# A change to a kernel

A Trainium2 kernel in raw Bass for eight cores. Each change is traced through the code before it is run; then its result is given, and at the end why.

## The inputs

From the reference program:

~~~python
D_MODEL = 4096
BATCH = 2
SEQ = 4096
DEPTH = 1
N_BRANCHES = 2
POOL_WIDTH = D_MODEL // 2
CONV_WIDTH = D_MODEL // 2
POOL_WINDOWS = (2, 4, 8, 16)
N_POOL_GROUPS = len(POOL_WINDOWS)
POOL_GROUP_DIM = POOL_WIDTH // N_POOL_GROUPS
CONV_K = 3
NORM_EPS = 1e-6
SPLIT_SIZES = (POOL_WIDTH, POOL_WIDTH, CONV_WIDTH, CONV_WIDTH, CONV_WIDTH, CONV_WIDTH,
               N_BRANCHES * D_MODEL)
PROJ_WIDTH = sum(SPLIT_SIZES)
SPLIT_POINTS = tuple(int(v) for v in np.cumsum(SPLIT_SIZES)[:-1])
def setup_inputs(seed: int = 0) -> dict:
    key = jax.random.key(seed)
    ks = jax.random.split(key, 11)
    d = D_MODEL
    x = jax.random.normal(ks[0], (BATCH, SEQ, d), jnp.float32)
    norm_w = 1.0 + 0.02 * jax.random.normal(ks[1], (DEPTH, d), jnp.float32)
    w_in = jax.random.normal(ks[2], (DEPTH, d, PROJ_WIDTH), jnp.float32) * d ** -0.5
    pool_w = jax.random.normal(ks[3], (DEPTH, N_POOL_GROUPS, POOL_GROUP_DIM, POOL_GROUP_DIM), jnp.float32) * POOL_GROUP_DIM ** -0.5
    pool_scale = 1.0 + 0.1 * jax.random.normal(ks[4], (DEPTH, POOL_WIDTH), jnp.float32)
    conv_w = jax.random.normal(ks[5], (DEPTH, CONV_K, CONV_WIDTH), jnp.float32) * CONV_K ** -0.5
    conv_b = 0.02 * jax.random.normal(ks[6], (DEPTH, CONV_WIDTH), jnp.float32)
    gate_b = 0.02 * jax.random.normal(ks[7], (DEPTH, N_BRANCHES, d), jnp.float32)
    w_branch = jax.random.normal(ks[8], (DEPTH, N_BRANCHES, POOL_WIDTH, d), jnp.float32) * POOL_WIDTH ** -0.5
    w_out = jax.random.normal(ks[9], (DEPTH, d, d), jnp.float32) * d ** -0.5
    final_norm_w = 1.0 + 0.02 * jax.random.normal(ks[10], (d,), jnp.float32)
    return {"x": x, "norm_w": norm_w, "w_in": w_in, "pool_w": pool_w,
            "pool_scale": pool_scale, "conv_w": conv_w, "conv_b": conv_b,
            "gate_b": gate_b, "w_branch": w_branch, "w_out": w_out,
            "final_norm_w": final_norm_w}
~~~

## The kernel

This version passes the check below. Parts that the changes do not touch are left out, as marked.

~~~python
import contextlib
import numpy as np
import concourse.bass as bass
import concourse.mybir as mybir
from concourse.bass_utils import run_bass_kernel_spmd
F32 = mybir.dt.float32
BF16 = mybir.dt.bfloat16
AF = mybir.ActivationFunctionType
ALU = mybir.AluOpType
NCORES = 8
D = 4096
TH = 512
T = 2 * TH
HALO = 16
TU = HALO + T
EPS = 1e-6
WINDOWS = (2, 4, 8, 16)
PC_NORMW = 0
# ... lines 19 to 21 left out
PC_CW2 = 80
PC_CB = 96
PC_GB0 = 112
PC_GB1 = 144
PC_FNW = 176
# ... lines 27 to 38 stand in the diff
            + [(0, 14), (0, 15), (1, 14), (1, 15)])
GROUPS += [("br", _n) for _n in range(32)]
NB = len(GROUPS)
GROUPS += [("wl", _n) for _n in range(3)] + [("wh", _n) for _n in range(3)] + [("wo", _n) for _n in range(3, 16)]
# ... lines 43 to 49 stand in the diff
    PLACE.append(_next)
    _turns[_next] += 1
    TURN.append(_turns[_next])
    BEFORE.append(max((_last[_q] for _q in range(_next, _next + _size) if _last[_q] is not None), default=None))
    for _q in range(_next, _next + _size):
        _last[_q] = _g
    _next = (_next + _size) % 4
# ... lines 57 to 61 left out
for _n in range(8):
    LEVELS_BEFORE.append(LEVELS_BEFORE[-1] + 2 * (_n // 2 + 1))
WIN_PAIRS = [g for g in GROUPS[:NA] if g[0] not in ("gl", "gh")] + [("gt", _n) for _n in (29, 30, 31)]
WIN_INDEX = {g: n for n, g in enumerate(WIN_PAIRS)}
WSLOT = 2048
RAW = {"22": 0, "21": 1, "12": 2, "11": 3}
RAW_ORDER = ("22", "21", "12", "11")
def has_halo(g):
    return GROUPS[g][0] in HALO_KINDS
def build_program():
    nc = bass.Bass("TRN2", target_bir_lowering=False)
    x_d = nc.dram_tensor("x", [16, 128, 4 * TH], F32, kind="ExternalInput").ap()
    xh_d = nc.dram_tensor("xh", [128, 32 * HALO], F32, kind="ExternalInput").ap()
    prm_d = nc.dram_tensor("prm", [128, NPRM], F32, kind="ExternalInput").ap()
# ... lines 76 to 81 stand in the diff
    ys_d = nc.dram_tensor("ys_hold", [NT, 128, 16 * TH], BF16).ap()
    gate_d = nc.dram_tensor("gate_hold", [32, 128, 4 * TH], F32).ap()
    mg_d = nc.dram_tensor("mg_hold", [NT, 128, 16 * TH], BF16).ap()
    xn_d = nc.dram_tensor("xn_hold", [16, 128, 4 * TH], F32).ap()
    es = contextlib.ExitStack()
    with es:
        def sbuf(name, cols, dt):
            return es.enter_context(nc.sbuf_tensor(name, [128, cols], dt))
        AREA = 16 * NT * TH // 2
        WCOLS = 2 * TU
        BIG = sbuf("BIG", AREA + 2 * WCOLS, F32)
        WR = sbuf("WR", 11 * WSLOT, BF16)
        SV = sbuf("SV", 7 * TH, F32)
        PL = sbuf("PL", 8 * TH, BF16)
        STG = sbuf("STG", NT * TH, BF16)
        PW = sbuf("PW", 2048, BF16)
        prm = sbuf("prm_sb", NPRM, F32)
        pos = sbuf("pos_sb", 16, F32)
        invc = sbuf("invc", 4 * 16, F32)
        hh = sbuf("hh", 32 * HALO, BF16)
        tmp16 = sbuf("tmp16", 2 * 16, F32)
        hc = sbuf("hc", 32, F32)
        ps = [es.enter_context(nc.psum_tensor(f"ps{i}", [128, 512], F32)) for i in range(8)]
        def semaphore(name):
# ... lines 106 to 124 stand in the diff
            "cv_made y_tap1 y_tap0 y_gated conv_y conv_tiles")
        gh_made, xl_made, g_mul, m_raw, m_tiles = semaphores("gh_made xl_made g_mul m_raw m_tiles")
        xn_made, facc_made, fmean_made, frs_made, fin_made = semaphores("xn_made facc_made fmean_made frs_made fin_made")
# ... lines 128 to 134 stand in the diff
        hi_in = [semaphore(f"hi{i}") for i in range(NT)]
        xr_in = [semaphore(f"xr{i}") for i in range(3)]
        xn_out = [semaphore(f"xo{i}") for i in range(3)]
        out_done = semaphore("out_done")
        block = es.enter_context(nc.Block())
        BIGb = BIG[:, :].bitcast(BF16)
        TILES = BIGb[:, 0:16 * NT * TH].rearrange("q (p t c) -> q p t c", p=16, t=NT)
        WA = BIG[:, AREA:AREA + WCOLS]
        WB = BIG[:, AREA + WCOLS:AREA + 2 * WCOLS]
        PLf = PL[:, :].bitcast(F32)
        STGf = STG[:, :].bitcast(F32)
        PWf = PW[:, :].bitcast(F32)
        ones = PWf[:, 0:128]
# ... lines 148 to 151 left out
        def tile(p, t):
            return BIGb[:, (p * NT + t) * TH:(p * NT + t + 1) * TH]
        def stg(t):
            return STG[:, t * TH:(t + 1) * TH]
        def raw(g, which, cols):
            at = (4 * (PLACE[g] // 2) + RAW[which]) * WSLOT + PLACE[g] % 2 * 1024
            return WR[:, at:at + cols]
        def shared(i, cols):
            return WR[:, (8 + i) * WSLOT:(8 + i) * WSLOT + cols]
        def wcols(g):
            return 1024 if GROUPS[g][0] in HALF_KINDS else 2048
# ... lines 163 to 170 left out
        def pcol(c):
            return prm[:, c:c + 1]
        def chunk(area, ch):
            return area[:, ch * T:(ch + 1) * T]
        def quadrant(area, th, ch):
            return area[:, ch * T + th * TH:ch * T + (th + 1) * TH]
# ... lines 177 to 185 stand in the diff
        def gate_quadrant(n, th, ch):
            if n % 4 == 0:
                return PIECES[2 * ch + th]
            return quadrant(GATE_BUF[n % 4], th, ch)
        def gate_loaded(n):
            return (32 if n % 4 == 0 else 16) * (n // 4 + 1)
        XR = [WA, WB, PLf]
        def dest(g, th, ch):
# ... lines 194 to 198 left out
            if kind in ("bc", "zc"):
                return quadrant(WA, th, ch)
            if kind in ("gt", "gl"):
                return quadrant(gate_area(n), th, ch)
            return {(0, 0): D2, (0, 1): S3[g % 2], (1, 0): S4[g % 2], (1, 1): S1[g % 2]}[th, ch]
        def pool_chunk(n, ch):
            return 4 * (n // 2) + n % 2 + 2 * ch
# ... lines 206 to 213 stand in the diff
                if kind == "zp":
                    t.wait_ge(pool_y, 4 * (n + 1))
# ... lines 216 to 223 stand in the diff
                    t.wait_ge(lo_in[m], 32)
                elif kind == "wh":
                    t.wait_ge(hi_in[m], 32)
            def operand(g, m, k):
                kind, n = GROUPS[g]
                upper = kind in ("gh", "wh") or kind == "br" and BRANCHES[n][0] == 1
                return tile(8 * upper + k, m)
            def product(g, m, name, fresh, halo=None):
# ... lines 232 to 234 left out
                ins = None
                for k in range(K):
                    if GROUPS[g][0] == "wh" and k == K - 1 and m == M3:
                        t.wait_ge(m_tiles, 16)
                    if halo is not None:
                        which, ch, first, made = halo
                        hk = k + 16 * (which[0] == "2")
                        h = t.matmul(halo_bank(g)[:, ch * HALO:(ch + 1) * HALO],
                                     raw(g, which, 2048)[:, k * 128:(k + 1) * 128], hh[:, hk * HALO:(hk + 1) * HALO],
                                     start=first and k == 0, stop=not first and k == K - 1)
                        if made is not None and k == K - 1:
                            h.then_inc(made, 1)
                    ins = t.matmul(bank(g, name)[:, 0:TH], w[:, k * 128:(k + 1) * 128], operand(g, m, k),
                                   start=fresh and k == 0, stop=k == K - 1, skip_group_check=not fresh)
                ins.then_inc(pe_prod, 1)
# ... lines 250 to 265 stand in the diff
                        t.wait_ge(hb_copied, HALOS_BEFORE[g])
                    for which in RAW_ORDER:
                        loaded(g, which)
                elif g >= 1 and has_halo(g - 1):
# ... lines 270 to 294 left out
                if kind == "zp":
                    t.wait_ge(pw_in, 16 * (n // 2 + 1))
                    t.wait_ge(pl_fixed, 4 * (n // 2 + 1))
                    for i, name in enumerate("BCDA"):
                        ch, th = i // 2, i % 2
                        t.wait_ge({"A": c22_made, "B": d2_made, "C": c11_made, "D": c21_made}[name], g + 1)
                        col = (n % 2 + 2 * ch) * 512
                        for kc in range(4):
                            ins = t.matmul(bank(g, name)[:, 0:TH], PW[:, col + kc * 128:col + (kc + 1) * 128],
                                           PL[:, kc * T + th * TH:kc * T + (th + 1) * TH],
                                           start=kc == 0, stop=kc == 3)
                        ins.then_inc(pe_mix, 1)
            t.wait_ge(facc_made, 16 * 4)
            t.wait_ge(ones_set, 2)
            t.wait_ge(c22_made, NG)
            t.wait_ge(c11_made, NG)
            for th in range(2):
                ins = t.matmul(ps[th][:, 0:TH], ones, FACC[th], start=True, stop=True)
            ins.then_inc(pe_fsum, 1)
        SQ = [PLf[:, 0:T], PLf[:, T:2 * T]]
        XP = [BIG[:, p * 4 * TH:(p + 1) * 4 * TH] for p in range(16)]
        ACC = SV[:, 0:T]
        RSA = SV[:, 2 * TH:4 * TH]
        RSB = SV[:, 4 * TH:6 * TH]
        HX = STGf[:, 2 * TH:3 * TH]
# ... lines 320 to 325 stand in the diff
        FROOT = SV[:, 0:T]
# ... lines 327 to 332 stand in the diff
                    a.wait_ge(x_in[p], 16)
                if i == 0:
                    a.activation(out=ACC, in_=chunk(XP[p], ch), func=AF.Square).then_inc(x_squared, 1)
                    continue
# ... lines 337 to 352 stand in the diff
                if kind == "gh":
                    a.wait_ge(gh_made, 4 * (n - 28))
                elif kind == "br":
                    a.wait_ge(g_mul, 4 * (n + 1))
                elif kind == "wl":
                    a.wait_ge(xl_made, 4 * (n + 1))
                elif kind in ("wh", "wo"):
# ... lines 360 to 362 left out
            def functions(g):
                kind, n = GROUPS[g]
                if kind == "zp":
                    a.wait_ge(c22_made, g + 1)
                    for ch in range(2):
                        a.activation(out=chunk(WB, ch), in_=chunk(WB, ch), func=AF.Silu).then_inc(zp_silu, 1)
                elif kind == "cc":
                    a.wait_ge(cv_made, 6 * (n + 1))
                    for ch in range(2):
                        c = n + 8 * ch
                        a.activation(out=chunk(WB, ch), in_=padded(WA, ch)[:, HALO:TU], func=AF.Identity,
                                     bias=pcol(PC_CB + c), scale=pcol(PC_CW2 + c)).then_inc(y_scaled, 1)
                elif kind == "zc":
                    a.wait_ge(c22_made, g + 1)
                    for ch in range(2):
                        a.activation(out=chunk(WA, ch), in_=chunk(WA, ch), func=AF.Silu).then_inc(zc_silu, 1)
                elif kind in ("gt", "gh"):
                    br, m = GATES[n]
# ... lines 381 to 384 left out
                    for ch in range(2):
                        area = chunk(gate_area(n), ch)
                        a.activation(out=area, in_=area, func=AF.Sigmoid,
                                     bias=pcol((PC_GB0, PC_GB1)[br] + m + 16 * ch)).then_inc(gate_sig, 1)
                elif kind in ("wh", "wo"):
                    for i in range(4):
# ... lines 391 to 393 left out
                        src = quadrant(XR[n % 3], th, ch)
                        if k < 2:
                            a.activation(out=FACC[th], in_=src, func=AF.Square).then_inc(xn_squared, 1)
# ... lines 397 to 399 left out
                        a.activation(out=FSQ, in_=src, func=AF.Square).then_inc(xn_squared, 1)
            for g in range(NG):
                i = g % 2
                copies_free(g)
                a.wait_ge(pe_prod, NT * g + M3 + 1)
                a.activation(out=S3[i], in_=bank(g, "A")[:, 0:TH], func=AF.Copy).then_inc(s3_copied, 1)
                a.wait_ge(pe_prod, NT * g + M1 + 1)
                a.activation(out=S1[i], in_=bank(g, "C")[:, 0:TH], func=AF.Copy).then_inc(s1_copied, 1)
# ... lines 408 to 410 left out
                if has_halo(g):
                    if kind == "up" and n % 2:
                        a.wait_ge(pl_fixed, 2 * n)
                    elif kind == "up" and n:
                        a.wait_ge(conv_y, 4 * n)
                    elif kind == "uc" and n % 2 == 0:
                        a.wait_ge(pl_fixed, 2 * (n + 2))
                    elif kind == "uc":
                        a.wait_ge(conv_y, 4 * n)
                    elif kind == "cc" and n:
                        a.wait_ge(cv_made, 6 * n)
                    a.wait_ge(pe_halo, HALOS_BEFORE[g] + 1)
# ... lines 423 to 426 left out
                a.wait_ge(pe_prod, NT * g + M4 + 1)
                a.activation(out=S4[i], in_=bank(g, "D")[:, 0:TH], func=AF.Copy).then_inc(s4_copied, 1)
            functions(NG - 1)
            a.wait_ge(fmean_made, 2)
            a.activation(out=FROOT, in_=FRS, func=AF.Sqrt).then_inc(frs_root, 1)
        def vector_program(v):
            def add(out, in0, in1):
                return v.tensor_tensor(out=out, in0=in0, in1=in1, op=ALU.add)
# ... lines 435 to 438 left out
            def loaded(g, which):
                v.wait_ge(w_in[4 * PLACE[g] + RAW[which]], 16 * TURN[g])
            def sums_first(g):
# ... lines 442 to 446 left out
                if g:
                    v.wait_ge(pe_prod, NT * (g - 1) + M3 + 1)
                sub(shared(0, n), raw(g, "12", n), raw(g, "22", n)).then_inc(t3_made, 1)
                loaded(g, "11")
                if g:
                    v.wait_ge(pe_prod, NT * (g - 1) + M1 + 1)
                add(shared(1, n), raw(g, "11", n), raw(g, "22", n)).then_inc(t1_made, 1)
            def sum_t4(g):
                n = wcols(g)
                loaded(g, "21")
                if g:
                    v.wait_ge(pe_prod, NT * (g - 1) + M4 + 1)
                sub(shared(2, n), raw(g, "21", n), raw(g, "11", n)).then_inc(t4_made, 1)
            def sum_t7(g):
                n = wcols(g)
                if has_halo(g):
                    v.wait_ge(pe_h21, HALOS_BEFORE[g] + 1)
                add(raw(g, "21", n), raw(g, "21", n), raw(g, "22", n)).then_inc(t7_made, 1)
            def sum_t6(g):
                n = wcols(g)
                if has_halo(g):
                    v.wait_ge(pe_h12, HALOS_BEFORE[g] + 1)
                add(raw(g, "12", n), raw(g, "11", n), raw(g, "12", n)).then_inc(t6_made, 1)
            def area_free(g):
                kind, n = GROUPS[g]
                if kind == "up" and n == 0:
                    v.wait_ge(h_raw, 32)
                elif kind == "up" and n % 2 or kind == "zp" and n % 2 == 0 or kind == "uc" and n % 2 == 0:
                    v.wait_ge(pl_fixed, 2 * (n if kind == "up" else n + 2))
                elif kind == "up" or kind in ("uc", "cc") and n % 2:
                    v.wait_ge(conv_y, 4 * n)
# ... lines 478 to 482 left out
                    v.wait_ge(y_tap0, 2 * (n + 1))
                elif kind == "zc":
                    v.wait_ge(y_gated, 2 * (n + 1))
                elif kind in ("gt", "gl"):
# ... lines 487 to 493 stand in the diff
                elif kind == "br" and n == 0:
                    v.wait_ge(gh_made, 12)
                elif kind == "br":
                    v.wait_ge(g_mul, 4 * n)
                elif kind == "wl" and n == 0:
# ... lines 499 to 505 left out
            def c12(g):
                area_free(g)
                v.wait_ge(s3_copied, g + 1)
                v.wait_ge(pe_prod, NT * g + M5 + 1)
                add(dest(g, 0, 1), bank(g, "B")[:, 0:TH], S3[g % 2]).then_inc(c12_made, 1)
            def c11(g):
                v.wait_ge(s4_copied, g + 1)
                v.tensor_tensor(out=D2, in0=S4[g % 2], in1=bank(g, "B")[:, 0:TH], op=ALU.subtract).then_inc(d2_made, 1)
                v.wait_ge(pe_prod, NT * g + M7 + 1)
                v.wait_ge(d2_made, g + 1)
                add(dest(g, 0, 0), bank(g, "C")[:, 0:TH], D2).then_inc(c11_made, 1)
            def c21_c22(g):
                v.wait_ge(pe_prod, NT * g + M2 + 1)
                v.wait_ge(s1_copied, g + 1)
                v.tensor_tensor(out=S1[g % 2], in0=S1[g % 2], in1=bank(g, "D")[:, 0:TH],
                                op=ALU.subtract).then_inc(d1_made, 1)
                add(dest(g, 1, 0), bank(g, "D")[:, 0:TH], S4[g % 2]).then_inc(c21_made, 1)
                v.wait_ge(d1_made, g + 1)
                add(dest(g, 1, 1), bank(g, "A")[:, 0:TH], S1[g % 2]).then_inc(c22_made, 1)
            def tiles_of(dst, made):
# ... lines 526 to 528 left out
                sub(dst(M7), dst(M7), dst(M4))
                sub(dst(M6), dst(M6), dst(M3)).then_inc(made, 1)
            RAW_TILE = {(0, 0): M3, (0, 1): M7, (1, 0): M6, (1, 1): M4}
            def up_pool(g, n):
                G = n // 2
                w, levels = WINDOWS[G], G + 1
# ... lines 535 to 544 stand in the diff
                    U = padded(WA, ch)
                    src = U
                    for lv in range(1, levels + 1):
                        lo, sh, dst = 2 ** lv - 1, 2 ** (lv - 1), padded(WB, lv % 2)
                        if lv > 1:
                            v.wait_ge(lvl_made, LEVELS_BEFORE[n] + ch * levels + lv - 1)
                        add(dst[:, lo:TU], src[:, lo:TU], src[:, lo - sh:TU - sh]).then_inc(lvl_made, 1)
                        src = dst
# ... lines 553 to 555 left out
                    v.scalar_tensor_tensor(out=pl, in0=src[:, HALO:TU], scalar=1.0 / w, in1=U[:, HALO:TU],
                                           op0=ALU.mult, op1=ALU.subtract).then_inc(pl_made, 1)
                    t16 = tmp16[:, ch * 16:(ch + 1) * 16]
                    v.wait_ge(inv_set, 1)
                    mul(t16, src[:, HALO:HALO + 16], invc[:, G * 16:(G + 1) * 16]).then_inc(t16_made, 1)
                    v.wait_ge(t16_made, 2 * n + ch + 1)
                    v.wait_ge(pl_made, 2 * n + ch + 1)
                    sub(pl[:, 0:16], t16, U[:, HALO:HALO + 16]).then_inc(pl_fixed, 1)
            def stg_free(n):
                if n:
                    v.wait_ge(ys_out, 16 * n)
            def zp_y(n):
                stg_free(4 * (n // 2) + n % 2)
                v.wait_ge(zp_silu, 2 * (n + 1))
                for i in range(4):
                    ch, th = i // 2, i % 2
                    v.wait_ge(pe_mix, 4 * n + i + 1)
                    v.scalar_tensor_tensor(out=stg(RAW_TILE[th, ch]), in0=bank(GROUPS.index(("zp", n)), "BCDA"[i])[:, 0:TH],
                                           scalar=pcol(PC_PSCALE + pool_chunk(n, ch)), in1=quadrant(WB, th, ch),
                                           op0=ALU.mult, op1=ALU.mult).then_inc(pool_y, 1)
# ... lines 576 to 578 left out
            def cc_v(g, n):
                v.wait_ge(c22_made, g + 1)
                for ch in range(2):
                    for th in range(2):
                        V = padded(WA, ch)[:, HALO + th * TH:HALO + (th + 1) * TH]
                        mul(V, V, quadrant(WB, th, ch)).then_inc(cv_made, 1)
                    v.wait_ge((ha_copied, hb_copied)[ch], HALOS_BEFORE[g] + 1)
                    Vh = padded(WA, ch)[:, 0:HALO]
                    mul(Vh, Vh, hc[:, ch * HALO:(ch + 1) * HALO]).then_inc(cv_made, 1)
            def cc_taps(n):
                for tap, col, made in ((1, PC_CW1, y_tap1), (2, PC_CW0, y_tap0)):
                    for ch in range(2):
                        c = n + 8 * ch
                        if tap == 1:
                            v.wait_ge(y_scaled, 2 * n + ch + 1)
# ... lines 594 to 596 left out
                        v.scalar_tensor_tensor(out=chunk(WB, ch), in0=padded(WA, ch)[:, HALO - tap:TU - tap],
                                               scalar=pcol(col + c), in1=chunk(WB, ch), op0=ALU.mult,
                                               op1=ALU.add).then_inc(made, 1)
            def bc_gate(g, n):
                v.wait_ge(c22_made, g + 1)
                v.wait_ge(y_tap0, 2 * (n + 1))
                for ch in range(2):
                    mul(chunk(WB, ch), chunk(WB, ch), chunk(WA, ch)).then_inc(y_gated, 1)
            def zc_y(n):
                stg_free(4 * (n // 2) + 2 + n % 2)
                v.wait_ge(y_gated, 2 * (n + 1))
                for ch in range(2):
                    v.wait_ge(zc_silu, 2 * n + ch + 1)
# ... lines 610 to 620 left out
            def br_gate(g, n):
                br, m = BRANCHES[n]
# ... lines 623 to 636 left out
                if m == 0:
                    v.wait_ge(ys_out, 16 * 16)
                elif m < 15:
                    v.wait_ge(mg_out, 16 * m)
                v.wait_ge(g_mul, 4 * (n + 1))
                for th in range(2):
                    for ch in range(2):
                        add(dst(RAW_TILE[th, ch]), gate_quadrant(n0, th, ch), gate_quadrant(n, th, ch)).then_inc(m_raw, 1)
                v.wait_ge(m_raw, 4 * (m + 1))
                tiles_of(dst, m_tiles)
            def wo_add(g, n):
                v.wait_ge(xr_in[n % 3], 16 * (n // 3 + 1))
                v.wait_ge(c22_made, g + 1)
                for ch in range(2):
                    for th in range(2):
                        q = quadrant(XR[n % 3], th, ch)
                        add(q, q, dest(g, th, ch)).then_inc(xl_made if GROUPS[g][0] == "wl" else xn_made, 1)
            def wo_squares(n):
                for i in range(4):
# ... lines 656 to 662 left out
                    add(FACC[th], FACC[th], FSQ).then_inc(facc_made, 1)
# ... lines 664 to 690 left out
            v.memset(ones, 1.0).then_inc(ones_set, 1)
# ... lines 692 to 696 left out
            v.reciprocal(out=invc[:], in_=invc[:]).then_inc(inv_set, 1)
            v.wait_ge(xh_squared, 1)
            v.sem_inc(hacc_made, 1)
            for i in range(5):
# ... lines 701 to 706 stand in the diff
                    v.sem_inc(acc_made, 1)
# ... lines 708 to 733 stand in the diff
                                           op1=ALU.mult).then_inc(h_raw, 1)
# ... lines 735 to 744 stand in the diff
                if g:
                    c21_c22(g - 1)
                if has_halo(g):
                    sum_t7(g)
# ... lines 749 to 763 left out
                if GROUPS[g] == ("br", 0):
                    v.wait_ge(pe_mix, 32)
                    v.memset(ones, 1.0).then_inc(ones_set, 1)
# ... lines 767 to 769 left out
            v.wait_ge(pe_fsum, 1)
            for th in range(2):
                v.tensor_scalar(out=FRS[:, th * TH:(th + 1) * TH], in0=ps[th][:, 0:TH], scalar1=1.0 / D, scalar2=EPS,
                                op0=ALU.mult, op1=ALU.add).then_inc(fmean_made, 1)
            v.wait_ge(frs_root, 1)
            for th in range(2):
                v.reciprocal(out=FRS[:, th * TH:(th + 1) * TH], in_=FROOT[:, th * TH:(th + 1) * TH]).then_inc(frs_made, 1)
            v.wait_ge(frs_made, 2)
            for n in FINAL_ORDER:
                if n < 13:
                    v.wait_ge(x_in[n], 32)
                for ch in range(2):
                    q = chunk(final_area(n), ch)
                    v.scalar_tensor_tensor(out=q, in0=q, scalar=pcol(PC_FNW + n + 16 * ch), in1=FRS, op0=ALU.mult,
                                           op1=ALU.mult).then_inc(fin_made, 1)
        FINAL_ORDER = [13, 14, 15] + list(range(13))
        def final_area(n):
            if n >= 13:
                return XR[n % 3]
            if n < 2:
                return WR[:, 4 * n * 1024:4 * (n + 1) * 1024].bitcast(F32)
            return BIG[:, (n - 2) * 4 * TH:(n - 1) * 4 * TH]
# ... lines 792 to 800 stand in the diff
                s.dma_start(out=gate_d[2 * m + br], in_=gate_area(n)[:, 0:4 * TH]).then_inc(
                    gate_out[gate_store(n)[0]], 16)
            STG3 = STG[:, :].rearrange("q (t c) -> q t c", t=NT)
            for kind, n in GROUPS[:NA]:
                if kind == "zp" or kind == "zc":
                    c = n if kind == "zp" else 8 + n
                    s.wait_ge(pool_tiles if kind == "zp" else conv_tiles, n + 1)
                    s.dma_start(out=ys_d[:, :, c * TH:(c + 1) * TH].rearrange("t q c -> q t c"),
                                in_=STG3).then_inc(ys_out, 16)
# ... lines 810 to 813 left out
            def gates_back(n):
                br, m = BRANCHES[n]
                if n % 4:
                    s.dma_start(out=GATE_BUF[n % 4][:, 0:4 * TH], in_=gate_d[2 * m + br]).then_inc(gate_in[n % 4], 16)
# ... lines 818 to 823 left out
            s.wait_ge(pe_mix, 32)
            s.wait_ge(pe_prod, at_group("gl", 29))
            s.wait_ge(gate_out[0], 16 * 4)
            gates_back(0)
            s.wait_ge(ys_out, 16 * 16)
            for m in range(NT):
                s.wait_ge(pe_prod, at_group("gl", 31) + m + 1)
# ... lines 831 to 840 stand in the diff
                s.dma_start(out=TILES[:, 8:16, m],
                            in_=ys_d[m][:, 8 * TH:16 * TH].rearrange("q (p c) -> q p c", p=8)).then_inc(hi_in[m], 16)
            gate_away(31)
            s.wait_ge(gate_out[0], 16 * 5)
            gates_back(3)
            def merged_out(m):
                s.wait_ge(m_tiles, m + 1)
                s.dma_start(out=mg_d[:, :, m * TH:(m + 1) * TH].rearrange("t q c -> q t c"), in_=STG3).then_inc(mg_out, 16)
# ... lines 849 to 853 left out
            s.wait_ge(mg_out, 16 * 14)
            for m in range(NT):
                s.wait_ge(pe_prod, NT * (NA + 29) + m + 1)
# ... lines 857 to 860 left out
            s.wait_ge(mg_out, 16 * 15)
            for m in range(NT):
                s.wait_ge(pe_prod, NT * (NB - 1) + m + 1)
# ... lines 864 to 874 left out
            s.wait_ge(pe_prod, NT * (NG - 1))
            for n in range(2):
                s.dma_start(out=final_area(n), in_=xn_d[n]).then_inc(x_in[n], 16)
            s.wait_ge(pe_prod, NT * NG)
            for n in range(2, 13):
                s.dma_start(out=final_area(n), in_=xn_d[n]).then_inc(x_in[n], 16)
            for i, n in enumerate(FINAL_ORDER):
                s.wait_ge(fin_made, 2 * (i + 1))
# ... lines 883 to 913 stand in the diff
        block.vector(vector_program)
        block.sync(sync_program)
        block.gpsimd(gpsimd_program)
    return nc
def _columns(kind, n):
    if kind in ("up", "zp"):
        a = 4 * (n // 2) + n % 2
        a, b = a, a + 2
        return (a, b) if kind == "up" else (16 + a, 16 + b)
    if kind in ("uc", "bc", "cc", "zc"):
        base = {"uc": 32, "bc": 48, "cc": 64, "zc": 80}[kind]
        return base + n, base + n + 8
    br, m = GATES[n]
    return 96 + 32 * br + m, 96 + 32 * br + m + 16
# ... lines 928 to 933 left out
def _prep_inputs(x, norm_w, w_in, pool_w, pool_scale, conv_w, conv_b, gate_b, w_branch, w_out, final_norm_w):
# ... lines 935 to 941 left out
    prm = np.zeros((128, NPRM), f)
# ... lines 943 to 945 left out
    prm[:, PC_CW1:PC_CW1 + 16] = colmat(conv_w[0, 1], 16)
    prm[:, PC_CW2:PC_CW2 + 16] = colmat(conv_w[0, 2], 16)
    prm[:, PC_CB:PC_CB + 16] = colmat(conv_b[0], 16)
    prm[:, PC_GB0:PC_GB0 + 32] = colmat(gate_b[0, 0], 32)
    prm[:, PC_GB1:PC_GB1 + 32] = colmat(gate_b[0, 1], 32)
    prm[:, PC_FNW:PC_FNW + 32] = colmat(final_norm_w, 32)
# ... lines 952 to 957 stand in the diff
    pool_hi = [c + 2 for c in pool_lo]
    wb = np.asarray(w_branch[0], f)
    wbr = np.stack([_blocks(wb[0], pool_lo, pool_hi, m, m + 16) if br == 0 else
                    _blocks(wb[1], list(range(8)), list(range(8, 16)), m, m + 16) for br, m in BRANCHES])
    wout = np.asarray(w_out[0], f)
    wo = np.stack([_blocks(wout, lo, hi, m, m + 16) for m in range(16)])
    in_maps = []
    for c in range(NCORES):
        t0 = c * per_core
        s0 = t0 % S
        xt = np.ascontiguousarray(xf[t0:t0 + T].T).reshape(2, 16, 128, T)
        xc = np.ascontiguousarray(xt.transpose(1, 2, 0, 3)).reshape(16, 128, 2 * T)
        halo = np.zeros((HALO, D), f)
        if s0 > 0:
# ... lines 972 to 978 stand in the diff
    in_maps, (B, S) = _prep_inputs(x, norm_w, w_in, pool_w, pool_scale, conv_w, conv_b, gate_b, w_branch, w_out,
                                   final_norm_w)
    if "nc" not in _NC_CACHE:
        _NC_CACHE["nc"] = build_program()
    nc = _NC_CACHE["nc"]
    res = run_bass_kernel_spmd(nc, in_maps, core_ids=list(range(NCORES)))
# ... lines 985 to 988 left out
    return np.concatenate(outs, axis=0).reshape(B, S, D).astype(np.float32)
~~~

## The check

Each version is built for the chip and then run in the instruction-level simulator with its race detector on. The run must end, and the outputs must be finite and agree with the reference within bounds. A version can fail by a data race, a semaphore race, a deadlock, NaN or inf, wrong values, a read of memory that it has not written, or a refusal by the build. The simulator fills memory that was never written with NaN and refuses most reads of bytes that still belong to an earlier tile.

## Change 1, to the kernel above

~~~diff
--- before.py
+++ after.py
@@ -27,12 +27,13 @@
 NPRM = 208
 M3, M1, M5, M7, M4, M6, M2 = range(7)
 NT = 7
+FIRST = 2
 GROUPS = []
 for _G in range(4):
-    GROUPS += [("up", 2 * _G), ("up", 2 * _G + 1), ("zp", 2 * _G), ("zp", 2 * _G + 1), ("gt", _G)]
+    GROUPS += [("up", 2 * _G), ("up", 2 * _G + 1), ("zp", 2 * _G), ("zp", 2 * _G + 1), ("gt", FIRST + _G)]
     for _p in (2 * _G, 2 * _G + 1):
         GROUPS += [("uc", _p), ("cc", _p), ("bc", _p), ("zc", _p)]
-GROUPS += [("gt", _n) for _n in range(4, 29)] + [("gl", _n) for _n in (29, 30, 31)] + [("gh", _n) for _n in (29, 30, 31)]
+GROUPS += [("gt", _n) for _n in range(FIRST + 4, 29)] + [("gl", _n) for _n in (29, 30, 31)] + [("gh", _n) for _n in (29, 30, 31)]
 NA = len(GROUPS)
 GATES = [(_n % 2, _n // 2) for _n in range(32)]
 BRANCHES = ([(0, 0), (0, 1), (1, 0), (1, 1)] + [(_n % 2, _n // 2) for _n in range(4, 28)]
@@ -43,7 +44,7 @@
 NG = len(GROUPS)
 HALF_KINDS = ("gl", "gh", "br", "wl", "wh")
 PLACE, TURN, BEFORE = [], [], []
-_next, _last, _turns = 0, [None] * 4, [0] * 4
+_next, _last, _turns = 0, [None] * 4, [1, 0, 1, 0]
 for _g, (_k, _i) in enumerate(GROUPS):
     _size = 1 if _k in HALF_KINDS else 2
     assert _next % _size == 0
@@ -76,6 +77,7 @@
     pos_d = nc.dram_tensor("pos", [128, 16], F32, kind="ExternalInput").ap()
     win_d = nc.dram_tensor("win", [len(WIN_PAIRS), 4, 128, 2048], F32, kind="ExternalInput").ap()
     pw_d = nc.dram_tensor("pw", [4, 128, 2048], F32, kind="ExternalInput").ap()
+    wf_d = nc.dram_tensor("wf", [8, 128, 2048], F32, kind="ExternalInput").ap()
     wbr_d = nc.dram_tensor("wbr", [32, 4, 128, 1024], F32, kind="ExternalInput").ap()
     wo_d = nc.dram_tensor("wo", [16, 4, 128, 2048], F32, kind="ExternalInput").ap()
     out_d = nc.dram_tensor("outT", [16, 128, 4 * TH], F32, kind="ExternalOutput").ap()
@@ -106,19 +108,20 @@
             return es.enter_context(nc.semaphore(name))
         def semaphores(names):
             return [semaphore(n) for n in names.split()]
-        pe_prod, pe_h21, pe_h12, pe_halo, pe_mix, pe_sums, pe_fsum = semaphores(
-            "pe_prod pe_h21 pe_h12 pe_halo pe_mix pe_sums pe_fsum")
+        pe_prod, pe_h21, pe_h12, pe_halo, pe_mix, pe_hsum, pe_sums, pe_first, pe_fsum = semaphores(
+            "pe_prod pe_h21 pe_h12 pe_halo pe_mix pe_hsum pe_sums pe_first pe_fsum")
         s3_copied, s1_copied, s4_copied, ha_copied, hb_copied = semaphores(
             "s3_copied s1_copied s4_copied ha_copied hb_copied")
-        zp_silu, zc_silu, y_scaled, gate_sig, x_squared, xh_squared, rs_root, h_copied = semaphores(
-            "zp_silu zc_silu y_scaled gate_sig x_squared xh_squared rs_root h_copied")
+        zp_silu, zc_silu, y_scaled, gate_sig, x_squared, xh_squared, hrs_root, rs_root, h_copied, first_sig = semaphores(
+            "zp_silu zc_silu y_scaled gate_sig x_squared xh_squared hrs_root rs_root h_copied first_sig")
         xn_squared, frs_root = semaphores("xn_squared frs_root")
         t3_made, t1_made, t7_made, t4_made, t6_made = semaphores("t3_made t1_made t7_made t4_made t6_made")
         c12_made, d2_made, c11_made, c21_made, d1_made, c22_made = semaphores(
             "c12_made d2_made c11_made c21_made d1_made c22_made")
         ones_set, inv_min, inv_set, acc_made, hacc_made, mean_made, rs_made = semaphores(
             "ones_set inv_min inv_set acc_made hacc_made mean_made rs_made")
-        h_raw, h_sums, hh_scaled, hh_made = semaphores("h_raw h_sums hh_scaled hh_made")
+        hmean_made, hrs_made, h_raw, h_sums, hh_made = semaphores("hmean_made hrs_made h_raw h_sums hh_made")
+        h_pool = semaphore("h_pool")
         lvl_made, pl_made, t16_made, pl_fixed, pool_y, pool_tiles = semaphores(
             "lvl_made pl_made t16_made pl_fixed pool_y pool_tiles")
         cv_made, y_tap1, y_tap0, y_gated, conv_y, conv_tiles = semaphores(
@@ -128,7 +131,7 @@
         w_in = [semaphore(f"w{i}") for i in range(16)]
         pw_in, prm_in, pos_in, xh_in = semaphores("pw_in prm_in pos_in xh_in")
         x_in = [semaphore(f"x{i}") for i in range(16)]
-        ys_out, mg_out = semaphores("ys_out mg_out")
+        ys_out, mg_out, first_out = semaphores("ys_out mg_out first_out")
         gate_out = [semaphore(f"go{i}") for i in range(3)]
         gate_in = [semaphore(f"gi{i}") for i in range(4)]
         lo_in = [semaphore(f"lo{i}") for i in range(NT)]
@@ -177,9 +180,9 @@
         def padded(area, ch):
             return area[:, ch * TU:(ch + 1) * TU]
         def gate_area(n):
-            return PLf if n < 4 or n == 31 else WA if n % 2 == 0 else WB
+            return PLf if n < FIRST + 4 or n == 31 else WA if n % 2 == 0 else WB
         def gate_store(n):
-            return (0, n) if n < 4 else (0, 4) if n == 31 else (1 + n % 2, (n - 4) // 2)
+            return (0, n - FIRST) if n < FIRST + 4 else (0, 4) if n == 31 else (1 + n % 2, (n - FIRST - 4) // 2)
         SHARED3 = WR[:, 8 * WSLOT:11 * WSLOT].rearrange("q (i c) -> q i c", i=3)[:, :, 1024:2048].bitcast(F32)
         PIECES = [WR[:, (8 + i) * WSLOT + 1024:(9 + i) * WSLOT].bitcast(F32) for i in range(3)] + [PWf[:, 512:1024]]
         GATE_BUF = [None, WB, WA, PLf]
@@ -206,8 +209,7 @@
         def tensor_program(t):
             def bank_free(g, name):
                 if g < 2:
-                    if g == 0 and name in "AB" or g == 0 and name == "C":
-                        t.wait_ge(mean_made, 3)
+                    t.wait_ge(first_sig, FIRST_OUT.index(4 * g + "ABCD".index(name)) + 1)
                     return
                 t.wait_ge({"A": c22_made, "B": d2_made, "C": c11_made, "D": c21_made}[name], g - 1)
                 kind, n = GROUPS[g - 2]
@@ -216,8 +218,9 @@
             def activations(g, m):
                 kind, n = GROUPS[g]
                 if g == 0:
-                    t.wait_ge(h_sums, 16 * 5)
+                    t.wait_ge(h_sums, 16 * 3)
                     t.wait_ge(h_copied, 16 * 2)
+                    t.wait_ge(h_pool, 16 * 2)
                 elif kind == "br":
                     t.wait_ge((lo_in if BRANCHES[n][0] == 0 else hi_in)[m], 16)
                 elif kind == "wl":
@@ -250,16 +253,32 @@
             def loaded(g, which):
                 t.wait_ge(w_in[4 * PLACE[g] + RAW[which]], 16 * TURN[g])
             t.wait_ge(ones_set, 1)
+            t.wait_ge(hacc_made, 6)
+            t.matmul(ps[2][:, 0:HALO], ones, STGf[:, 0:HALO], start=True, stop=True).then_inc(pe_hsum, 1)
             t.wait_ge(acc_made, 32)
             for th in range(2):
-                t.matmul(ps[th][:, 0:TH], ones, SV[:, th * TH:(th + 1) * TH], start=True, stop=True)
-            t.wait_ge(hacc_made, 6)
-            t.matmul(ps[2][:, 0:HALO], ones, STGf[:, 0:HALO], start=True, stop=True).then_inc(pe_sums, 1)
+                t.matmul(ps[th][:, 0:TH], ones, SV[:, th * TH:(th + 1) * TH], start=True, stop=True).then_inc(pe_sums, 1)
+            for p in range(16):
+                if p % 2 == 0:
+                    t.wait_ge(w_in[FIRST_SEM[p // 2]], 16)
+                if p == 0:
+                    t.wait_ge(mean_made, 2)
+                    t.wait_ge(hmean_made, 1)
+                t.wait_ge(h_raw, 2 * (p + 1))
+                for ch in range(2):
+                    for col in range(4):
+                        at = p // 2 * WSLOT + p % 2 * 1024 + ch * 512 + col * 128
+                        for th in range(2):
+                            ins = t.matmul(ps[2 * col + th][:, 0:TH], WR[:, at:at + 128],
+                                           HRAW[p % 2][:, (2 * ch + th) * TH:(2 * ch + th + 1) * TH],
+                                           start=p == 0 and ch == 0, stop=p == 15 and ch == 1)
+                ins.then_inc(pe_first, 1)
             for g in range(NG):
                 halo = has_halo(g)
                 if halo:
                     if g == 0:
                         t.wait_ge(hh_made, 1)
+                        t.wait_ge(first_sig, 2)
                     if g >= 1:
                         t.wait_ge(d2_made, g)
                     if HALOS_BEFORE[g]:
@@ -320,6 +339,8 @@
         HSQ = STGf[:, 0:TH]
         HRS = D2[:, 0:64]
         HRAW = [PL[:, 0:4 * TH], PL[:, 4 * TH:8 * TH]]
+        FIRST_OUT = [0, 5, 2, 1, 3, 4, 6, 7]
+        FIRST_SEM = [0, 1, 2, 3, 8, 9, 10, 11]
         FACC = [STGf[:, 0:TH], STGf[:, TH:2 * TH]]
         FSQ = STGf[:, 2 * TH:3 * TH]
         FRS = STGf[:, 0:T]
@@ -327,6 +348,8 @@
         def scalar_program(a):
             a.wait_ge(xh_in, 16)
             a.activation(out=HSQ, in_=HX, func=AF.Square).then_inc(xh_squared, 1)
+            a.wait_ge(hmean_made, 1)
+            a.activation(out=HRS[:, 16:32], in_=HRS[:, 0:16], func=AF.Sqrt).then_inc(hrs_root, 1)
             for i in range(32):
                 p, ch = i // 2, i % 2
                 if ch == 0:
@@ -337,16 +360,26 @@
                 if i >= 3:
                     a.wait_ge(acc_made, i - 1)
                 a.activation(out=SQ[i % 2], in_=chunk(XP[p], ch), func=AF.Square).then_inc(x_squared, 1)
-            a.wait_ge(mean_made, 3)
-            a.activation(out=HRS[:, 16:32], in_=HRS[:, 0:16], func=AF.Sqrt)
-            a.activation(out=RSB, in_=RSA, func=AF.Sqrt).then_inc(rs_root, 1)
+            for th in range(2):
+                a.wait_ge(mean_made, th + 1)
+                a.activation(out=RSB[:, th * TH:(th + 1) * TH], in_=RSA[:, th * TH:(th + 1) * TH],
+                             func=AF.Sqrt).then_inc(rs_root, 1)
             for p in range(16):
                 a.wait_ge(h_raw, 2 * (p + 1))
                 a.activation(out=tile(p, M3), in_=HRAW[p % 2][:, 0:TH], func=AF.Copy).then_inc(h_copied, 1)
                 a.activation(out=tile(p, M4), in_=HRAW[p % 2][:, 3 * TH:4 * TH], func=AF.Copy).then_inc(h_copied, 1)
+            a.wait_ge(h_copied, 16 * 2)
+            a.wait_ge(h_sums, 16 * 3)
+            a.wait_ge(h_pool, 16 * 2)
+            a.wait_ge(pe_first, 16)
+            for b in FIRST_OUT:
+                n, ch, th = b // 4, b // 2 % 2, b % 2
+                br, m = GATES[n]
+                a.activation(out=quadrant((PLf, WB)[n], th, ch), in_=ps[b][:, 0:TH], func=AF.Sigmoid,
+                             bias=pcol((PC_GB0, PC_GB1)[br] + m + 16 * ch)).then_inc(first_sig, 1)
             def copies_free(g):
                 if g < 2:
-                    a.wait_ge(rs_made, 3)
+                    a.wait_ge(rs_made, 2)
                     a.wait_ge(h_raw, 32)
                     return
                 kind, n = GROUPS[g - 2]
@@ -487,7 +520,7 @@
                     buf, before = gate_store(n)
                     if before:
                         v.wait_ge(gate_out[buf], 16 * before)
-                    elif n >= 4:
+                    elif n >= FIRST + 4:
                         v.wait_ge(conv_y, 32)
                 elif kind == "gh" and n > 29:
                     v.wait_ge(gh_made, 4 * (n - 29))
@@ -535,10 +568,12 @@
                 v.wait_ge(ha_copied, HALOS_BEFORE[g] + 1)
                 v.wait_ge(hb_copied, HALOS_BEFORE[g] + 1)
                 v.wait_ge(c22_made, g + 1)
-                if n % 2 == 0 and n:
+                if n == 0:
+                    v.wait_ge(first_out, 32)
+                elif n % 2 == 0:
                     v.wait_ge(pe_mix, 4 * n)
+                    v.wait_ge(conv_y, 4 * n)
                     v.wait_ge(gate_out[0], 16 * G)
-                    v.wait_ge(conv_y, 4 * n)
                 for ch in range(2):
                     if n or ch:
                         v.wait_ge(pl_fixed, 2 * n + ch)
@@ -701,6 +736,17 @@
                 half = 256 >> i
                 v.wait_ge(hacc_made, i + 1)
                 add(HSQ[:, 0:half], HSQ[:, 0:half], HSQ[:, half:2 * half]).then_inc(hacc_made, 1)
+            v.wait_ge(pe_hsum, 1)
+            v.tensor_scalar(out=HRS[:, 0:16], in0=ps[2][:, 0:HALO], scalar1=1.0 / D, scalar2=EPS, op0=ALU.mult,
+                            op1=ALU.add).then_inc(hmean_made, 1)
+            v.wait_ge(hrs_root, 1)
+            v.reciprocal(out=HRS[:, 32:48], in_=HRS[:, 16:32]).then_inc(hrs_made, 1)
+            v.wait_ge(prm_in, 16)
+            v.wait_ge(hrs_made, 1)
+            for c in range(32):
+                ins = v.scalar_tensor_tensor(out=hh[:, c * HALO:(c + 1) * HALO], in0=HX[:, c * HALO:(c + 1) * HALO],
+                                             scalar=pcol(PC_NORMW + c), in1=HRS[:, 32:48], op0=ALU.mult, op1=ALU.mult)
+            ins.then_inc(hh_made, 1)
             for i in range(32):
                 v.wait_ge(x_squared, i + 1)
                 if i == 0:
@@ -708,26 +754,21 @@
                     continue
                 v.wait_ge(acc_made, i)
                 add(ACC, ACC, SQ[i % 2]).then_inc(acc_made, 1)
-            v.wait_ge(pe_sums, 1)
             for th in range(2):
+                v.wait_ge(pe_sums, th + 1)
                 v.tensor_scalar(out=RSA[:, th * TH:(th + 1) * TH], in0=ps[th][:, 0:TH], scalar1=1.0 / D, scalar2=EPS,
                                 op0=ALU.mult, op1=ALU.add).then_inc(mean_made, 1)
-            v.tensor_scalar(out=HRS[:, 0:16], in0=ps[2][:, 0:HALO], scalar1=1.0 / D, scalar2=EPS, op0=ALU.mult,
-                            op1=ALU.add).then_inc(mean_made, 1)
-            v.wait_ge(rs_root, 1)
-            v.reciprocal(out=HRS[:, 32:48], in_=HRS[:, 16:32]).then_inc(rs_made, 1)
             for th in range(2):
+                v.wait_ge(rs_root, th + 1)
                 v.reciprocal(out=RSA[:, th * TH:(th + 1) * TH], in_=RSB[:, th * TH:(th + 1) * TH]).then_inc(rs_made, 1)
-            v.wait_ge(prm_in, 16)
-            v.wait_ge(rs_made, 3)
-            for c in range(32):
-                ins = v.scalar_tensor_tensor(out=hh[:, c * HALO:(c + 1) * HALO], in0=HX[:, c * HALO:(c + 1) * HALO],
-                                             scalar=pcol(PC_NORMW + c), in1=HRS[:, 32:48], op0=ALU.mult, op1=ALU.mult)
-            ins.then_inc(hh_made, 1)
+            v.wait_ge(rs_made, 2)
             for p in range(16):
                 H = HRAW[p % 2]
                 if p >= 2:
                     v.wait_ge(h_copied, 2 * (p - 1))
+                    v.wait_ge(h_pool, 2 * (p - 1))
+                    v.wait_ge(h_sums, 3 * (p - 1))
+                    v.wait_ge(pe_first, p - 1)
                 for ch in range(2):
                     v.scalar_tensor_tensor(out=H[:, ch * T:(ch + 1) * T], in0=chunk(XP[p], ch),
                                            scalar=pcol(PC_NORMW + p + 16 * ch), in1=RSA, op0=ALU.mult,
@@ -735,10 +776,8 @@
                 v.wait_ge(h_raw, 2 * (p + 1))
                 a11, a21, a12, a22 = (H[:, i * TH:(i + 1) * TH] for i in range(4))
                 add(tile(p, M1), a11, a22).then_inc(h_sums, 1)
-                add(tile(p, M5), a11, a12).then_inc(h_sums, 1)
                 sub(tile(p, M7), a12, a22).then_inc(h_sums, 1)
                 sub(tile(p, M6), a21, a11).then_inc(h_sums, 1)
-                add(tile(p, M2), a21, a22).then_inc(h_sums, 1)
             sums_first(0)
             sum_t4(0)
             for g in range(NG):
@@ -792,9 +831,13 @@
         def sync_program(s):
             s.dma_start(out=HX, in_=xh_d).then_inc(xh_in, 16)
             s.dma_start(out=pos[:], in_=pos_d).then_inc(pos_in, 16)
+            s.dma_start(out=prm[:], in_=prm_d).then_inc(prm_in, 16)
             for p in range(16):
                 s.dma_start(out=XP[p], in_=x_d[p]).then_inc(x_in[p], 16)
-            s.dma_start(out=prm[:], in_=prm_d).then_inc(prm_in, 16)
+            s.wait_ge(first_sig, 8)
+            for n in range(FIRST):
+                br, m = GATES[n]
+                s.dma_start(out=gate_d[2 * m + br], in_=(PLf, WB)[n][:, 0:4 * TH]).then_inc(first_out, 16)
             def gate_away(n):
                 br, m = GATES[n]
                 s.wait_ge(gate_sig, 2 * (n + 1))
@@ -831,10 +874,10 @@
                 s.dma_start(out=TILES[:, 0:8, m], in_=ys_d[m][:, 0:8 * TH].rearrange("q (p c) -> q p c", p=8)).then_inc(
                     lo_in[m], 16)
             gate_away(29)
-            s.wait_ge(gate_out[2], 16 * 13)
+            s.wait_ge(gate_out[2], 16 * 12)
             gates_back(1)
             gate_away(30)
-            s.wait_ge(gate_out[1], 16 * 14)
+            s.wait_ge(gate_out[1], 16 * 13)
             gates_back(2)
             for m in range(NT):
                 s.wait_ge(pe_prod, at_group("gh", 31) + m + 1)
@@ -883,31 +926,48 @@
                 s.dma_start(out=out_d[n], in_=final_area(n)[:, 0:4 * TH]).then_inc(out_done, 16)
             s.wait_ge(out_done, 16 * 16)
         def gpsimd_program(p):
-            for g in range(NG):
+            def weights_in(g, which):
                 kind, n = GROUPS[g]
-                cols = wcols(g)
+                block_no = {"11": 0, "12": 1, "21": 2, "22": 3}[which]
+                if kind == "br":
+                    src = wbr_d[n][block_no]
+                elif kind in ("wl", "wh", "wo"):
+                    src = wo_d[n][block_no]
+                else:
+                    src = win_d[WIN_INDEX["gt" if kind in ("gl", "gh") else kind, n]][block_no]
+                if kind in ("gl", "wl"):
+                    src = src[:, 0:1024]
+                elif kind in ("gh", "wh"):
+                    src = src[:, 1024:2048]
+                if g < 2:
+                    p.wait_ge(pe_first, 2 * (4 * g + RAW[which] + 1))
+                else:
+                    after = {"22": M7, "21": M7, "12": M6, "11": M2}[which]
+                    p.wait_ge(pe_prod, NT * BEFORE[g] + after + 1)
+                p.dma_start(out=raw(g, which, wcols(g)), in_=src, max_dma_last_dim=8192).then_inc(
+                    w_in[4 * PLACE[g] + RAW[which]], 16)
+            for i in range(8):
+                if i < 2:
+                    p.wait_ge(x_in[14 + i], 16)
+                p.dma_start(out=WR[:, i * WSLOT:(i + 1) * WSLOT], in_=wf_d[i], max_dma_last_dim=8192).then_inc(
+                    w_in[FIRST_SEM[i]], 16)
+            for i in range(16):
+                H = HRAW[i % 2]
+                a11, a21, a12, a22 = (H[:, q * TH:(q + 1) * TH] for q in range(4))
+                p.wait_ge(h_raw, 2 * (i + 1))
+                p.tensor_tensor(out=tile(i, M5), in0=a11, in1=a12, op=ALU.add).then_inc(h_pool, 1)
+                p.tensor_tensor(out=tile(i, M2), in0=a21, in1=a22, op=ALU.add).then_inc(h_pool, 1)
+                if i >= 4 and i % 2 == 0:
+                    weights_in((i - 4) // 8, RAW_ORDER[(i - 4) // 2 % 4])
+            weights_in(1, "12")
+            weights_in(1, "11")
+            p.dma_start(out=PW[:, :], in_=pw_d[0], max_dma_last_dim=8192).then_inc(pw_in, 16)
+            for g in range(2, NG):
                 for which in RAW_ORDER:
-                    block_no = {"11": 0, "12": 1, "21": 2, "22": 3}[which]
-                    if kind == "br":
-                        src = wbr_d[n][block_no]
-                    elif kind in ("wl", "wh", "wo"):
-                        src = wo_d[n][block_no]
-                    else:
-                        src = win_d[WIN_INDEX["gt" if kind in ("gl", "gh") else kind, n]][block_no]
-                    if kind in ("gl", "wl"):
-                        src = src[:, 0:1024]
-                    elif kind in ("gh", "wh"):
-                        src = src[:, 1024:2048]
-                    if BEFORE[g] is not None:
-                        after = {"22": M7, "21": M7, "12": M6, "11": M2}[which]
-                        p.wait_ge(pe_prod, NT * BEFORE[g] + after + 1)
-                    p.dma_start(out=raw(g, which, cols), in_=src, max_dma_last_dim=8192).then_inc(
-                        w_in[4 * PLACE[g] + RAW[which]], 16)
+                    weights_in(g, which)
+                kind, n = GROUPS[g]
                 if kind == "up" and n % 2 == 0:
-                    if n:
-                        p.wait_ge(pe_mix, 4 * n)
-                    else:
-                        p.wait_ge(pe_sums, 1)
+                    p.wait_ge(pe_mix, 4 * n)
                     p.dma_start(out=PW[:, :], in_=pw_d[n // 2], max_dma_last_dim=8192).then_inc(pw_in, 16)
         block.tensor(tensor_program)
         block.scalar(scalar_program)
@@ -952,6 +1012,10 @@
     lo, hi = list(range(16)), list(range(16, 32))
     wi = np.asarray(w_in[0], f)
     win = np.stack([_blocks(wi, lo, hi, *_columns(kind, n)) for kind, n in WIN_PAIRS])
+    first = [c for n in range(FIRST) for c in _columns("gt", n)]
+    wf = np.stack([np.concatenate([wi[r * 128:(r + 1) * 128, c * 128:(c + 1) * 128]
+                                   for q in (2 * i, 2 * i + 1) for r in (q, q + 16) for c in first], axis=1)
+                   for i in range(8)])
     pw = np.ascontiguousarray(
         np.asarray(pool_w[0], f).reshape(4, 4, 128, 4, 128).transpose(0, 2, 3, 1, 4)).reshape(4, 128, 2048)
     pool_lo = [4 * (n // 2) + n % 2 for n in range(8)]
@@ -972,7 +1036,7 @@
             halo[:] = xf[t0 - HALO:t0]
         xh = np.ascontiguousarray(halo.T.reshape(32, 128, HALO).transpose(1, 0, 2)).reshape(128, 32 * HALO)
         pos = np.broadcast_to((s0 + 1 + np.arange(16, dtype=f))[None, :], (128, 16)).copy()
-        in_maps.append({"x": xc, "xh": xh, "prm": prm, "pos": pos, "win": win, "pw": pw, "wbr": wbr, "wo": wo})
+        in_maps.append({"x": xc, "xh": xh, "prm": prm, "pos": pos, "win": win, "wf": wf, "pw": pw, "wbr": wbr, "wo": wo})
     return in_maps, (B, S)
 _NC_CACHE = {}
 def kernel(x, norm_w, w_in, pool_w, pool_scale, conv_w, conv_b, gate_b, w_branch, w_out, final_norm_w):
~~~

### Trace

1. The hunks in order.
 - Constants: FIRST = 2. Gates 0 and 1 leave GROUPS; the early gt slots become gates 2..5, the later ones 6..28. `_turns` starts at [1,0,1,0].
 - New DRAM input wf; new semaphores pe_hsum, pe_first, hrs_root, first_sig, hmean_made, hrs_made, h_pool, first_out; hh_scaled goes.
 - gate_area and gate_store shift by FIRST.
 - Tensor: bank_free for g < 2, activations(0), a halo sum, and a 16-trip first phase into all eight banks.
 - Scalar: halo root early, per-half root, sigmoid of eight banks into PLf and WB.
 - Vector: halo scaling moves ahead; M5 and M2 tiles leave; up_pool(0) waits on first_out.
 - Sync: prm earlier, two gate stores, gate_out counts 12 and 13.
 - Pool: wf loads, M5/M2 sums, weight loads interleaved.
 - Host: wf.

2. Slot turns. Group 0 has size 2 at place 0, group 1 at place 2, so PLACE is 0 and 2 and TURN is 2 with the initial 1. Semaphore w_in[4*PLACE+RAW]: group 0 uses 0..3, group 1 uses 8..11. FIRST_SEM = [0,1,2,3,8,9,10,11] gives each +16 from wf. Group 0 then waits 16*2 = 32. Half kinds at place 1 or 3 start at turn 0, untouched by wf. A half-kind at place 0 uses semaphore 0..3, turn counted on. Closed.

3. WR layout. wf chunk i sits at i*WSLOT, 2048 bf16. raw(0,"22") is at (0+0)*WSLOT, raw(0,"21") at WSLOT; raw(1,which) is at (4+RAW)*WSLOT. So chunk i is raw(i//4, RAW_ORDER[i%4]). The load of (g, which) waits pe_first >= 2*(4g+RAW+1): for g=0, "22", 2, meaning p=0 and 1 are done, the readers of chunk 0. For g=1 "11": 16. The increment sits on the last matmul of trip p, and matmuls complete in program order by the Trainium skill's tensor engine page.

4. Does Pool deadlock? At i=4 Pool waits pe_first 2, which needs h_raw 4 and wf 0. At i=6: pe_first 4; i=14: (10//8=1, RAW_ORDER[5%4=1]) "21", pe_first 2*(4+1+1)=12. i=12 is (1,"22"), 10. i=4,6,8,10 cover group 0. Trip p needs h_raw 2(p+1); vector at p waits h_pool 2(p-1), pe_first p-1, h_sums 3(p-1). At Pool i=14, vector has made h_raw 30, so pe_first 12 (p ≤ 11) is available. Trailing loads want 14 and 16. No cycle among these. mean_made and hmean_made both precede rs_made.

5. HRAW reuse. p writes the buffer of p-2, whose readers are scalar (h_copied 2(p-1)), Pool (h_pool 2(p-1)), vector (h_sums 3(p-1)) and tensor (pe_first p-1). For p=2 that is 2,2,3,1: all of p=0. Scalar's and Pool's increments come in order. Last reader: PLf sigmoid output overwrites HRAW; scalar waits h_copied 32, h_sums 48, h_pool 32, pe_first 16. PLf as SQ: squares were read before acc_made 32, which vector passed before h_raw. Closed.

6. TILES against XP: XP[p] occupies BIG fp32 columns p*2048..; tile(p,t) occupies bf16 (p*7+t)*512, so fp32 (p*7+t)*256, p*1792 to p*1792+1792. Tiles of p lie in [1792p, 1792p+1792), XP[p] starts at 2048p. For p=1, tiles 1792..3584 cover XP[0] (0..2048) and XP[1] (2048..4096). Writers of tile(p) now include Pool: does it wait for the reads of XP[p] and XP[p-1]? Pool waits h_raw 2(p+1), which completes both scalings of p. Tiles end at 1792(p+1) ≤ 2048(p+1), so no later XP is touched. XP ends at 32768 while AREA = 16*7*512/2 = 28672. XP[14] starts at 28672, so XP[14] and XP[15] lie over WA and WB: 2*WCOLS = 4*1040 = 4160, ending at 32832.

7. WB sigmoid output: WB starts at 28672+2080 = 30752, over XP[15] (30720..32768). The sigmoid of gate 1 follows h_sums 48, which vector issues after h_raw 32, so all XP reads ended. `quadrant(WB, th, ch)` covers 2048 columns from 30752 to 32800, inside the allocation 32832. Closed.

8. Vector writes to D2 and S buffers. HRS = D2[:,0:64] is early. ACC = SV[0:T], RSA = SV[2TH:4TH], RSB = SV[4TH:6TH]; D2's location and S3/S1/S4 are unseen, but there are seven SV quarters and copies_free keeps rs_made 2 (both reciprocals) and h_raw 32 (RSA last read). The old count 3 included the halo reciprocal; that is now behind hh. Does the scalar's group-0 copy or vector's D2 write come after HRS reads by the halo scalings? Vector program itself, with hh_made; the tensor engine's halo matmuls wait hh_made 1. Vector c11's D2 write waits s4_copied and hence tensor products that follow hh_made. Closed.

9. HRAW of RSA: `v.wait_ge(rs_made, 2)` stands before the scalings. Mean: tensor_scalar for th waits pe_sums th+1, each matmul increments 1. Is bank 0 read by vector while tensor writes bank 0 in the first phase? That waits mean_made 2 and hmean_made 1; bank 2 was read for hmean. Closed. `ones` is PWf[:,0:128]; the PW load now comes after `weights_in(1,"11")`, pe_first 16, later than the halo and mean ones-matmuls in order.

10. HX and HSQ: hacc_made 6 before the halo sum; STGf[:,0:HALO] is HSQ. HX at STGf 2TH..3TH read by scalings before hh_made. STG's first later write is zp_y, vector, long after. prm: sync loads it, vector waits prm_in 16; scalar sigmoid reads pcol through hh/h_raw waits, transitively after prm_in. Closed.

11. Bank drain: column block col of first = _columns("gt",0) then gate 1; `_columns` gives m, m+16 for GATES[n], so col = 2n+ch, bank 2*col+th = 4n+2ch+th. Scalar uses n=b//4, ch=b//2%2, th=b%2: same. Accumulation: start at p==0, ch==0 per bank; each bank holds one group, so first_mm clears nobody else's bits. Weight order in wf: q in (2i,2i+1), r in (q,q+16), c of 4: at = p%2*1024+ch*512+col*128. Matches. HRAW index (2ch+th)*TH equals chunk ch, half th. Closed.

12. Is bank(g,name) mapped as 4g+"ABCD".index? bank lies in left-out lines; bank_free names FIRST_OUT.index(4*g+index), consistent with g%2. FIRST_OUT = [0,5,2,1,3,4,6,7] is a permutation of eight. The halo bank for g=0: `first_sig 2` covers banks 0 and 5. The halo_bank line is unseen; 5 is group 1's B, which the second place in the order fits, since group 0's products use 0..3.

13. Scalar's first_sig deadlock: sigmoid waits pe_first 16, h_copied, no dependence on group 0. Tensor group 0 waits first_sig. Vector after h_sums does sums_first(0), waits on the second weight loads only. sum writes shared(0..2) at 8*WSLOT up, untouched by wf. No cycle.

14. PLf and WB after storing: first_out 32 waited by vector in up_pool(0) before `add(dst...)` into WB and pl. Does anything write WB earlier? dest for "up" group is in left-out lines; up writes U = padded(WA). area_free for up 0 waits h_raw 32, WA over XP. WA spans 28672..30752, over XP[14] and 32 columns of XP[15]; sigmoid output starts at 30752, disjoint. Scalar's halo copies of an up go to WA's HALO part. Group 1 is ("up",1), also WA, waiting pl_fixed 2. Closed.

15. Does WA group-0 output race with the tile(15,...) writes? Tiles end at 28672. Closed. Pool reads of HRAW end before up_pool's PL write, through first_out, sigmoid, h_pool 32.

16. gate_store: n=2..5 give (0,0..3); 31 gives (0,4). n≥6: (1+n%2,(n-6)//2): n=6→(1,0), n=7→(2,0), 28→(1,11), 30→(1,12), 29→(2,11). Totals: buffer 2 odd 7..29 = 12; buffer 1 even 6..30 = 13. These match 16*12 and 16*13; gate_out[0] 16*5 and 16*4 fit. For gate n=2 `before`=0 and n<6: PLf writing waits nothing new; but n=2 comes after up_pool(0), so after first_out. But gate_sig: `gate_away` waits `gate_sig, 2*(n+1)`, and gate 2 is now the first counted.

17. Is gate_sig short by four? Sigmoids of gates 0 and 1 increment first_sig, not gate_sig. Kinds gt/gh with n 2..31 give at most 60 from gt,gh, unlike 64 before. gate_away(2) waits 6, met only after gate 4's sigmoid (2,3,4 → 6). gate 3's area PLf waits gate_out[0] 16*1, which needs gate_away(2). Gate 2 alone yields gate_sig 2, so sync waits for 6 while vector at gate 3 waits for gate_out[0] ≥ 16. The printed body `s.wait_ge(gate_sig, 2 * (n + 1))` is unchanged context. The escape would be a hidden increment: lines 381 to 384 sit in functions before the loop and hold waits by position; gl/gh share n, so 29..31 count once under gh.

18. Could gate_sig advance elsewhere before? Only the printed loop adds `.then_inc(gate_sig, 1)`, two per gate. In the passing kernel gate 0 gives 2 = 2*(0+1), which fits n counted from 0 with no other increment. With 2 as the first, 2 < 6. Furthermore up_pool(2) also waits gate_out[0] 16*1 before its PL write, so vector stops there, in G=1.

19. Up_pool(2): `v.wait_ge(gate_out[0], 16 * G)` = 16. The store of gate 2 is its only source, and sync holds at gate_sig 6. Scalar can reach gate 3's sigmoid only after group G=1's zp, which needs up_pool(2) and its pl_fixed. A closed cycle, on every schedule.

20. Forecast: the first phase, the slot turns and the banks close. The count of gate_sig does not: sync at 6 against 2, with vector behind gate_out[0]. A deadlock is expected, certain on every schedule.

Verdict before the run: it deadlocks (chance of passing: 6 in 100).

### Result

The version deadlocked.

~~~text
DeadlockException: Deadlock detected!
simulate(): machine quiescent with 5 timeline(s) still parked — deadlock:
  Core 0: DVE waits for SP, SP waits for ACT, ACT waits for DVE.
  Core 0: DVE is stuck at I-19062 (EventSemaphore, just before kernel.py:471): ys_out (Sem208) is 32 and must be >= 48. SP I-23602 (DMACopy, kernel.py:851) would add 16, but comes 3 instructions after I-23599, where SP is stuck; 13 more instructions would add to it.
  Core 0: SP is stuck at I-23599 (EventSemaphore, just before kernel.py:844): gate_sig (Sem117) is 2 and must be >= 6. ACT I-17060 (Activation, kernel.py:420) would add 1, but comes 50 instructions after I-17010, where ACT is stuck; 57 more instructions would add to it.
  Core 0: ACT is stuck at I-17010 (EventSemaphore, just before kernel.py:458): conv_y (Sem160) is 4 and must be >= 8. DVE I-19065 (TensorTensor, kernel.py:471) would add 1, but comes 3 instructions after I-19062, where DVE is stuck; 27 more instructions would add to it.
  Core 0: PL is stuck at I-24126 (EventSemaphore, just before kernel.py:947): pe_prod (Sem100) is 96 and must be >= 97. PE I-2651 (Matmult, kernel.py:250) would add 1, but comes 17 instructions after I-2634, where PE is stuck; 827 more instructions would add to it.
  Core 0: PE is stuck at I-2634 (EventSemaphore, just before kernel.py:250): t6_made (Sem130) is 13 and must be >= 14. DVE I-19075 (TensorTensor, kernel.py:467) would add 1, but comes 13 instructions after I-19062, where DVE is stuck; 118 more instructions would add to it.
~~~

## Trying a fix

Steps 16 to 20 found it: SP needs `gate_sig` 6 and holds 2, as `gate_away(2)` keeps a threshold numbered from gate 0. DVE's `ys_out` 32 of 48 and ACT's `conv_y` 4 of 8 close the circle. Only that threshold needs `FIRST` subtracted.

~~~diff
--- before.py
+++ after.py
@@ -841,5 +841,5 @@
             def gate_away(n):
                 br, m = GATES[n]
-                s.wait_ge(gate_sig, 2 * (n + 1))
+                s.wait_ge(gate_sig, 2 * (n + 1 - FIRST))
                 s.dma_start(out=gate_d[2 * m + br], in_=gate_area(n)[:, 0:4 * TH]).then_inc(
                     gate_out[gate_store(n)[0]], 16)
~~~

Gate 2 now waits for 2 and gate 31 for 60, which matches two sigmoids for each of 30 gates and the message's 2 plus 58 increments. The store counts 12, 13 and 5 agree with `gate_store`. The gates stored under `first_out` are ordered before `gates_back` through DVE. Left-out lines that index gates or groups could still hide a later fault, but those printed are consistent, so a pass is likely. Chance of passing: 86 in 100.

The patched version passed the check.

The run confirms that the shifted threshold cures the fault, in the simulator; the patched version was not run on a chip. Each gate's store again waits for that gate's own two sigmoids, so no order is added and nothing of the change is given up. The printed lines show no other wait on `gate_sig`; whether a left-out line holds one was not read.

## Why change 1 failed

A wait is met only by increments that can be issued without it having passed; that follows from the code and the message. Before the change gate 0 was the first to raise `gate_sig`, so a threshold numbered from 0 was right. A chip would hang likewise (not run); the Trainium skill's page on debugging hangs lists unsatisfiable semaphore waits as a usual cause.

The trace in hindsight. Step 17 decided it, and the first half of step 18 confirmed it. Three steps misplace DVE. Step 17's "vector at gate 3 waits for gate_out[0] ≥ 16" names a wait that the code has but that DVE never reaches: it stops earlier, in `zc_y(1)`, whose `stg_free(3)` wants a third store of `ys_out`. Step 18's "so vector stops there, in G=1" is false: `up_pool(2)` is never entered. Step 20's "vector behind gate_out[0]" repeats it. Step 19's ring through `gate_out[0]` is not the one reported, which is DVE to SP to ACT to DVE; its SP end is exact. Step 12's halo bank and step 8's D2 rested on left-out lines, and step 17 guessed at others. The patched version passed, so in the simulator the first phase, the slot turns and the store totals hold together with the shifted wait.

To carry over. When a change takes members out of a numbered series, so that they no longer raise its semaphore, recompute every wait on that semaphore that uses the member's number, starting with the first remaining member, and compare it with the increments that can be issued without that wait having passed.
